# A change to a kernel

A Trainium2 kernel in raw Bass. Each change is traced through the code before it is run; then its result is given, and at the end why.

## The inputs

From the reference program:

~~~python
D_MODEL = 1024
BATCH = 1
SEQ = 1024
DEPTH = 1
DEC_BATCH = 8
DEC_SEQ = 8
PAST_LEN = 256
PAGE_SIZE = 128
MIX = D_MODEL
HEAD_DIM = 64
NSA_WIDTH = D_MODEL // 2
NSA_HEADS = NSA_WIDTH // HEAD_DIM
NSA_KV_HEADS = 2
NSA_GROUP = NSA_HEADS // NSA_KV_HEADS
NSA_BLOCK = 64
NSA_TOPK = 16
WINDOW = 512
N_NSA_KV = 6
DN_WIDTH = D_MODEL // 4
DN_HEADS = DN_WIDTH // HEAD_DIM
DN_DK = HEAD_DIM
DN_DV = HEAD_DIM
DN_CONV_W = 4
DN_CHUNK = 64
DN_CONV_DIM = 3 * DN_WIDTH
S5_WIDTH = D_MODEL - NSA_WIDTH - DN_WIDTH
S5_GROUP_CH = 16
S5_GROUPS = S5_WIDTH // S5_GROUP_CH
S5_STATE = 64
D_FF = 4 * D_MODEL
Q_BLOCK = 128
NORM_EPS = 1e-6
BIG = 1e9
NEG_INF = -1e30
SPLIT_WIDTHS = (NSA_WIDTH, N_NSA_KV * NSA_KV_HEADS * HEAD_DIM, NSA_HEADS * 3,
                3 * DN_WIDTH, DN_HEADS, DN_HEADS, DN_WIDTH, S5_WIDTH)
IN_WIDTH = sum(SPLIT_WIDTHS)
kernel_name = 'hymba_nsa_gdn_s5_decode_step'
~~~

The reference program's inputs, by name, type and shape:

~~~text
x_prompt: float32 [1, 1024, 1024]
x_sample: float32 [8, 8, 1024]
cache_nsa_kv: float32 [1, 20, 128, 4, 2, 64]
cache_win_kv: float32 [1, 8, 256, 2, 2, 64]
state_dn_conv: float32 [1, 8, 3, 768]
state_dn: float32 [1, 8, 4, 64, 64]
state_s5_re: float32 [1, 8, 16, 64]
state_s5_im: float32 [1, 8, 16, 64]
page_table: int32 [8, 2]
ln1: float32 [1, 1024]
ln2: float32 [1, 1024]
ln_f: float32 [1024]
w_in: float32 [1, 1024, 2592]
w_out: float32 [1, 1024, 1024]
nsa_wck: float32 [1, 2, 64]
nsa_wcv: float32 [1, 2, 64]
dn_conv_w: float32 [1, 768, 4]
dn_a_log: float32 [1, 4]
dn_dt_bias: float32 [1, 4]
dn_norm_w: float32 [1, 64]
s5_lambda_re: float32 [1, 16, 64]
s5_lambda_im: float32 [1, 16, 64]
s5_log_step: float32 [1, 16]
s5_b_re: float32 [1, 16, 64, 16]
s5_b_im: float32 [1, 16, 64, 16]
s5_c_re: float32 [1, 16, 16, 64]
s5_c_im: float32 [1, 16, 16, 64]
s5_d: float32 [1, 256]
s5_w_glu: float32 [1, 256, 256]
mlp_up: float32 [1, 1024, 4096]
mlp_down: float32 [1, 4096, 1024]
~~~

## The kernel

This version passes the check below. Parts that the changes do not touch are left out, as marked.

~~~python
from contextlib import ExitStack
import numpy as np
import concourse.bass as bass
from concourse import mybir
P = 128
F32 = mybir.dt.float32
F32R = mybir.dt.float32r
I32 = mybir.dt.int32
ALU = mybir.AluOpType
ACT = mybir.ActivationFunctionType
AX = mybir.AxisListType
D = 1024
KT = D // P
SEQ = 1024
NB, NQ = 8, 8
TOK = SEQ + NB * NQ
TILES = SEQ // P + 1
ROWS = [P] * (TILES - 1) + [NB * NQ]
TS = TILES - 1
PADT = TILES * P
# ... lines 21 to 79 left out
    same = (p // 8 == i // 8) & (p < 64) & (i < 64)
# ... lines 81 to 96 left out
    at, cols = 0, []
# ... lines 98 to 104 left out
        self.eng, self.sem, self.n = eng, sem, 0
# ... lines 106 to 111 left out
def two_names(nc, stack, name, shape, **place):
    with nc.sbuf_tensor(f"{name}_raw", shape, F32, **place) as raw:
        pass
    return raw, stack.enter_context(nc.sbuf_tensor(f"{name}_lo", shape, F32R, **place))
def norm_transpose(nc, m, name, gain, outT, source, load):
    with ExitStack() as ctx:
        sb = lambda n, s: ctx.enter_context(nc.sbuf_tensor(f"{name}_{n}", s, F32))
        sem = m.sem
# ... lines 120 to 134 left out
        with nc.Block() as block:
# ... lines 136 to 151 left out
            def _(act):
# ... lines 153 to 159 left out
                def split(t):
                    n = ROWS[t]
                    act.wait_ge(evacuated, 2 * (t + 1))
                    act.activation(hiT[:, :, t * P:t * P + n], whole[:, t % 2, :, :n], ACT.Copy).then_inc(hi_made, 1)
# ... lines 164 to 175 left out
            def _(dve):
                link = Link(dve, vec)
                def subtract(t):
                    n = ROWS[t]
                    dve.wait_ge(hi_made, t + 1)
                    dve.tensor_tensor(loT[:, :, t * P:t * P + n], whole[:, t % 2, :, :n], hiT[:, :, t * P:t * P + n],
                                      ALU.subtract).then_inc(lo_made, 1)
# ... lines 183 to 192 left out
                for t in range(TILES):
                    n = ROWS[t]
                    dve.wait_ge(squared, t + 1)
                    dve.tensor_scalar(stat[:n, 1, t:t + 1], stat[:n, 0, t:t + 1], 1.0 / D, EPS,
                                      ALU.mult, ALU.add).then_inc(var_ready, 1)
# ... lines 198 to 222 left out
class InputNorm:
    def __init__(self, nc, m, stack, slots, xn, junk, gain):
        self.m, self.slots, self.xn, self.junk, self.gain = m, slots, xn, junk, gain
        sem = lambda n: m.sem(f"ln1_{n}")
# ... lines 227 to 252 left out
    def scalar(self, act, round_weights):
# ... lines 254 to 256 left out
        act.activation(self.gain, m.ps[:, 4:6, :].rearrange("p a n -> p (a n)"), ACT.Copy).then_inc(self.gain_made, 1)
        for t in range(TILES + 2):
# ... lines 259 to 263 left out
            if t >= 2:
                h = t - 2
                act.wait_ge(self.turned, h + 1)
                act.activation(m.hT2[0][:, :, h * P:h * P + ROWS[h]], self.banks(h), ACT.Copy).then_inc(self.hi_made, 1)
            if t == 3:
                round_weights(0)
    def vector(self, dve, rest_of_weights):
        link = Link(dve, self.vec)
        stat = self.stat
        def low(t):
            cols = slice(t * P, t * P + ROWS[t])
            dve.wait_ge(self.hi_made, t + 1)
            dve.tensor_tensor(self.m.hT2[1][:, :, cols], self.banks(t), self.m.hT2[0][:, :, cols], ALU.subtract).then_inc(self.lo_made, 1)
        def variance(t):
            n = ROWS[t]
            dve.wait_ge(self.squared, t + 1)
            dve.tensor_scalar(stat[:n, 1, t:t + 1], stat[:n, 0, t:t + 1], 1.0 / D, EPS, ALU.mult, ALU.add).then_inc(self.var_ready, 1)
# ... lines 281 to 323 left out
def project(nc, m, name, chunks, widths, units, evacuation, feature, banks=range(8), side=None, evac=None,
            preload=None, out_by_dve=False, out_by_act=False):
    side = side or {}
    with ExitStack() as ctx:
        sem = lambda n: m.sem(f"{name}_{n}")
        NC, W, BANKS = len(chunks), KT * max(widths), len(banks)
# ... lines 330 to 335 left out
        hi, lo = (ctx.enter_context(nc.sbuf_tensor(f"{name}_{n}", [P, 2, W], F32R)) for n in ("whi", "wlo"))
        hi_made, lo_made, product = (sem(n) for n in ("hi_made", "lo_made", "product"))
        evac = evac or [sem("evac_act"), sem("evac_dve")]
        ends = [max(u for u, unit in enumerate(units) if unit[0] == c) + 1 for c in range(NC)]
# ... lines 340 to 346 left out
        with nc.Block() as block:
# ... lines 348 to 359 left out
            def _(act):
                def round_weights(c):
                    act.wait_ge(w_loaded, 16 * (c + 1))
                    if c >= 2:
                        act.wait_ge(product, ends[c - 2])
                    n = KT * widths[c]
                    act.activation(hi[:, c % 2, :n], raw[:, :n], ACT.Copy).then_inc(hi_made, 1)
# ... lines 367 to 377 left out
            def _(dve):
                def rest_of_weights(c):
                    dve.wait_ge(hi_made, c + 1)
                    n = KT * widths[c]
                    dve.tensor_tensor(lo[:, c % 2, :n], raw[:, :n], hi[:, c % 2, :n], ALU.subtract).then_inc(lo_made, 1)
# ... lines 383 to 413 left out
TOKEN_ORDER = (3, 0, 1, 2)
def token_projection(nc, m, tokens):
# ... lines 416 to 419 left out
    def evacuation(eng, scalar, u):
        i, t = units[u]
        rows, c = ROWS[t], TOKEN_ORDER[i]
        src, dst = m.ps[:rows, banks[u % 7], :width], tokens[:rows, t, width * c:width * (c + 1)]
# ... lines 424 to 443 left out
def query_projection(nc, m):
    with ExitStack() as ctx:
# ... lines 446 to 452 left out
        squares, sums = m.dnx[:, 0:4, 0:TOK], m.dnx[:, 4, 0:TOK]
        qp_evac = [m.sem("qp_evac_act"), m.sem("qp_evac_dve")]
        loaded, tap, conv_made, silu_made = (m.sem(f"conv_{n}") for n in ("loaded", "tap", "made", "silu"))
        def evacuation(eng, scalar, u):
            c, n = units[u]
            o, w = GROUPS_N[n]
            for g in range(G):
                half, scale = slice(64 * g, 64 * g + 64), 0.125 * 2.0 ** (4 * g + c + 1)
                src, dst = m.ps[half, u % 8, :w], m.qT[half, c, o:o + w]
# ... lines 462 to 475 left out
        def take_sums(dve):
            dve.wait_ge(sums_turned, 1)
            dve.wait_ge(norm_filled, 1)
            for t0, t1, n in ((0, TS, P), (TS, TILES, NB * NQ)):
# ... lines 480 to 483 left out
                dst = m.qk_norm[:n, t0:t1, :].rearrange("p t (f x) -> p t f x", f=4)
                dve.tensor_scalar(dst[:, :, 0:2], src[:, :, 0:2, 0:2], 1e-6, 64.0, ALU.add, ALU.mult).then_inc(sums_made, 1)
                dve.tensor_scalar(dst[:, :, 2:4], src[:, :, 2:4, 0:2], 1e-6, None, ALU.add).then_inc(sums_made, 1)
# ... lines 487 to 524 left out
        def scalar(act, u):
# ... lines 526 to 533 left out
            if u == 8:
                act.wait_ge(conv_made, 5)
                for g, (o, w) in enumerate(GROUPS_N):
                    act.wait_ge(summed, g + 1)
                    act.activation(sums[:, o:o + w], m.ps[:, 4 + g, :w], ACT.Copy).then_inc(sums_kept, 1)
        project(nc, m, "qp", m.w_in[:4], [P] * 4, units, evacuation, True,
                side={"gpsimd": load, "sync": load_next, "vector": vector, "scalar": scalar, "tensor": tensor}, evac=qp_evac, preload=m.query_raw)
def feature_and_s5(nc, m):
    with ExitStack() as ctx:
# ... lines 543 to 547 left out
        s5 = S5(nc, m, ctx, evac)
# ... lines 549 to 557 left out
        def evacuation(eng, scalar, u):
# ... lines 559 to 561 left out
            if c < 2:
                dst = s5.uT[:, c, :, o // 8:(o + w) // 8]
                src = src.rearrange("p (b t) -> p t b", t=8)
            elif n < 2:
                dst = m.dnx[:, c - 2, 3 + o:3 + o + w]
            else:
                dst, part = m.dnx[:, c - 2, 3 + o:3 + SEQ], src[:, :SEQ - o]
# ... lines 569 to 572 left out
                dst = m.dnx[:, c - 2, 3 + SEQ:].rearrange("p (b s) -> p b s", b=NB)[:, :, 3:]
                src = src[:, SEQ - o:].rearrange("p (b s) -> p b s", b=NB)
            return eng.activation(dst, src, ACT.Copy) if scalar else eng.tensor_copy(dst, src)
        def stores(sp, evac):
            s5.store(sp)
# ... lines 578 to 582 left out
            sp.wait_ge(s5.stored, 32)
        def gpsimd(pool, _):
            norm.pad(pool)
            pool.dma_start(m.convbuf[:], m.state_conv).then_inc(conv_in, 16)
            s5.load(pool)
            pool.wait_ge(norm.normed, 6)
            pool.memset(m.dnx[:, :, 0:3], 0.0).then_inc(conv_put, 1)
            pool.wait_ge(conv_in, 16)
            pool.wait_ge(conv_put, 1)
# ... lines 592 to 598 stand in the diff
                pool.tensor_copy(m.conv_last[:, f], m.dnx[:, f, SEQ:SEQ + 3]).then_inc(conv_kept, 1)
                pool.tensor_copy(m.convbuf[:, f], m.dnx[:, f, 3 + SEQ:].rearrange("p (b s) -> p b s", b=NB)[:, :, NQ:NQ + 3]
                                 ).then_inc(conv_kept, 1)
        project(nc, m, "fp", m.w_in[10:FEAT] + m.w_in[4:10], [P] * 8, units, evacuation, True, banks,
                {"sync": stores, "gpsimd": gpsimd, "scalar": s5.scalar, "vector": s5.vector, "tensor": s5.tensor, "sync_first": lambda sp, _: norm.load(sp),
                 "scalar_before": norm.scalar, "vector_before": norm.vector,
                 "tensor_first": lambda pe, _: norm.spread_gain(pe), "tensor_before": turn}, evac, m.feat_raw, out_by_act=True)
STORES_OF_INPUT = 2 + 1 + 1 + NB + 1 + 2
# ... lines 607 to 612 stand in the diff
    def __init__(self, nc, m, stack, u_out):
        self.m, self.u_out = m, u_out
        M, N = self.M, self.NBLK
        sb = lambda n, s: stack.enter_context(nc.sbuf_tensor(f"s5_{n}", s, F32))
        flat = m.mixT[:].rearrange("p k n -> p (k n)")
        self.ba = flat[:, 0:4096].rearrange("p (r k m n) -> p r k m n", r=2, k=self.T, m=M)
        self.ca = flat[:, 4096:8192].rearrange("p (r k m n) -> p r k m n", r=2, k=self.T, m=M)
        self.z, self.tmp = (flat[:, o:o + 2048].rearrange("p (r m n) -> p r m n", r=2, m=M) for o in (0, 2048))
        self.table_b = flat[:, 8192:8704].rearrange("p (m n) -> p m n", m=M)
        self.gelu, self.sigm = (flat[:, o:o + 2 * TOK].rearrange("p (c n) -> p c n", c=2) for o in (0, 2 * TOK))
        self.uT = m.uT[:].rearrange("p c (t b) -> p c t b", t=self.T)
        self.bat = sb("bat", [P, 2, self.T, 2, P])
        bat = self.bat[:].rearrange("p r k c n -> p (r k c n)")
        self.t1, self.t2 = (bat[:, o:o + 1792].rearrange("p (k m n) -> p k m n", k=7, m=M) for o in (0, 1792))
        self.tb = bat[:, 0:2048].rearrange("p (c t n) -> p c t n", c=2, t=self.T)
        self.hp = sb("hp", [P, 2, M, self.COLS])
        hp = self.hp[:].rearrange("p r m n -> p (r m n)")
        self.hold_t = hp[:, 0:2048].rearrange("p (k m n) -> p k m n", k=self.T, m=M)
# ... lines 631 to 649 stand in the diff
    LOADS = 5 + 8
    def load(self, pool):
        m = self.m
        at, w = CONST_AT["quarter"]
        for dst, src in ((self.par[:], m.a["s5_par"]), (self.dvec[:], m.a["s5_d"]), (self.h0[:], m.a["s5_h0"]),
                         (self.wglu[:], m.a["w_glu"]), (self.quarter[:], m.const[:, at:at + w])):
            pool.dma_start(dst, src).then_inc(self.loaded, 16)
        for dst, src in ((self.bw, m.a["s5_b"]), (self.cw, m.a["s5_c"])):
# ... lines 658 to 675 stand in the diff
        act.activation(v[:, self.DT, 0:8], self.par[:, self.LS], ACT.Exp).then_inc(self.e1, 1)
        act.activation(self.cw[:, 1], self.cw[:, 1], ACT.Copy, scale=-1.0).then_inc(self.neg_made, 1)
        act.wait_ge(self.e2, 1)
        act.activation(v[:, self.MAG], v[:, self.T0], ACT.Exp).then_inc(self.e1, 1)
        act.wait_ge(self.trig_in, 1)
        act.activation(v[:, self.COS], v[:, self.RC], ACT.Sin).then_inc(self.trig, 1)
        act.activation(v[:, self.SIN], v[:, self.RS], ACT.Sin).then_inc(self.trig, 1)
    def scalar(self, act, u):
        m = self.m
        if u == 0:
            self.scalar_params(act)
        if u in (7, 8):
            for f in range(4 * (u - 7), 4 * (u - 7) + 4):
# ... lines 689 to 698 stand in the diff
                act.wait_ge(self.yprod, f + 1)
                dst = self.gelu[:, ct, :].rearrange("p (c e) -> p e c", e=self.T)[:, ps[0]:ps[0] + n, :]
                act.activation(dst, m.ps[:, f % 5, :n * self.COLS].rearrange("p (e c) -> p e c", e=n),
                               ACT.Gelu_apprx_tanh).then_inc(self.gelu_made, 1)
        if u == 19:
            for g, (o, w) in enumerate(GROUPS_N):
                act.wait_ge(self.glu, g + 1)
                act.activation(self.sigm[:, :, o:o + w], m.ps[:, 2 * (g % 2):2 * (g % 2) + 2, :w], ACT.Sigmoid).then_inc(self.sig_made, 1)
    def vector(self, dve, u):
# ... lines 708 to 710 left out
            self.powers(dve)
            self.input_matrix(dve)
        if u == 3:
            self.input_powers(dve)
        if u == 6:
            self.output_powers(dve)
# ... lines 717 to 725 stand in the diff
                dve.wait_ge(self.sig_made, g + 1)
                dve.tensor_tensor(self.m.mixT[:, 6:8, o:o + w], self.gelu[:, :, o:o + w], self.sigm[:, :, o:o + w],
                                  ALU.mult).then_inc(self.mix_made, 1)
    def angles(self, dve):
        v, par, tt, link = self.v, self.par, dve.tensor_tensor, self.link
        DT, TH, K, RS, RC, T0, T1, T2 = (self.DT, self.TH, self.K, self.RS, self.RC, self.T0, self.T1, self.T2)
# ... lines 732 to 736 left out
        link(dve.tensor_scalar(v[:, K], v[:, TH], 1.0 / (2 * np.pi), 12582912.0, ALU.mult, ALU.add))
        link(dve.tensor_scalar(v[:, K], v[:, K], 12582912.0, None, ALU.subtract))
# ... lines 739 to 741 left out
        link(dve.scalar_tensor_tensor(v[:, T1], v[:, K], -c1, v[:, TH], ALU.mult, ALU.add))
        link(dve.scalar_tensor_tensor(v[:, T1], v[:, K], -c2, v[:, T1], ALU.mult, ALU.add))
        link(dve.scalar_tensor_tensor(v[:, T1], v[:, K], -c3, v[:, T1], ALU.mult, ALU.add))
# ... lines 745 to 750 left out
    def powers(self, dve):
        v, ak, at, tt, link, M = self.v, self.ak, self.at, dve.tensor_tensor, self.link, self.M
        dve.wait_ge(self.trig, 2)
        dve.wait_ge(self.e1, 2)
        for ri, part in ((0, self.COS), (1, self.SIN)):
# ... lines 756 to 772 left out
        v, par, tt, link, bb, ba = self.v, self.par, dve.tensor_tensor, self.link, self.bb, self.ba
# ... lines 774 to 791 left out
        for ri, (x, y, op) in enumerate(((0, 1, ALU.subtract), (1, 0, ALU.add))):
# ... lines 793 to 797 left out
        tt, link, t1, t2, ba = dve.tensor_tensor, self.link, self.t1, self.t2, self.ba
        n = self.T - 1
        b = lambda ri: self.over_k(self.bb[:, ri], n)
        for ri, op in ((0, ALU.subtract), (1, ALU.add)):
# ... lines 802 to 808 left out
        T, ca, cw, t, tt, link = self.T, self.ca, self.cw, self.hold_t, dve.tensor_tensor, self.link
        c = lambda ri: self.over_k(cw[:, ri], T)
        dve.wait_ge(self.neg_made, 1)
        for ri, op in ((0, ALU.add), (1, ALU.subtract)):
# ... lines 813 to 818 left out
    def phases(self, dve):
        v, tt, link, cs, M, N, ta, tb = self.v, dve.tensor_tensor, self.link, self.cs, self.M, self.NBLK, self.table_a, self.table_b
        link(dve.tensor_copy(cs[:, 0, :, 0:1], v[:, self.COS, 8:16].unsqueeze(2)))
        link(dve.tensor_copy(cs[:, 1, :, 0:1], v[:, self.SIN, 8:16].unsqueeze(2)))
        n = 1
        while n < N:
            cn, sn = (cs[:, ri, :, n - 1:n].to_broadcast([P, M, n]) for ri in range(2))
            tt(ta[:, :, :n], cs[:, 1, :, :n], sn, ALU.mult)
            tt(tb[:, :, :n], cs[:, 0, :, :n], sn, ALU.mult)
            tt(cs[:, 0, :, n:2 * n], cs[:, 0, :, :n], cn, ALU.mult)
            link(tt(cs[:, 1, :, n:2 * n], cs[:, 1, :, :n], cn, ALU.mult))
            tt(cs[:, 0, :, n:2 * n], cs[:, 0, :, n:2 * n], ta[:, :, :n], ALU.subtract)
            last = tt(cs[:, 1, :, n:2 * n], cs[:, 1, :, n:2 * n], tb[:, :, :n], ALU.add)
            n *= 2
            if n < N:
# ... lines 834 to 849 stand in the diff
        link(tt(z[:, 1], z[:, 1], tmp[:, 1], ALU.subtract))
        for ri in range(2):
            for mm in range(M):
# ... lines 853 to 858 stand in the diff
        tt(tmp[:, 0], z[:, 1], cs[:, 1], ALU.mult)
        tt(h[:, 1], z[:, 0], cs[:, 1], ALU.mult)
        link(tt(tmp[:, 1], z[:, 1], cs[:, 0], ALU.mult))
        dve.memset(hp[:, :, :, 0:1], 0.0)
        tt(h[:, 0], h[:, 0], tmp[:, 0], ALU.subtract)
        link(tt(h[:, 1], h[:, 1], tmp[:, 1], ALU.add))
# ... lines 865 to 886 stand in the diff
            dve.scalar_tensor_tensor(self.tb[:, ct, 0, :], self.m.ident[:], self.dvec[:, ct:ct + 1], self.tb[:, ct, 0, :],
                                     ALU.mult, ALU.add).then_inc(self.tb_ready, 1)
    def tensor(self, pe, u):
        m, T = self.m, self.T
        if u in (7, 8):
            pe.wait_ge(self.bb_made, 1)
            pe.wait_ge(self.ba_made, 1)
            for f in range(4 * (u - 7), 4 * (u - 7) + 4):
                if f >= 4:
                    pe.wait_ge(self.bat_out, f - 3)
                for i in range(4):
                    q = 4 * f + i
                    ri, k, ct = q // (2 * T), q // 2 % T, q % 2
                    last = pe.transpose(m.ps[:, f % 4, i * P:(i + 1) * P],
                                        self.ba[:, ri, k, 4 * ct:4 * ct + 4, :].rearrange("p m n -> p (m n)"), m.ident[:])
                last.then_inc(self.turned, 1)
# ... lines 903 to 911 stand in the diff
                        for q in range(4):
                            mm = 4 * ct + q
                            rhs = self.ca[:, ri, lo - 1:hi - 1, mm, :] if lo else self.cw[:, ri, mm, :]
# ... lines 915 to 928 stand in the diff
                self.outputs(pe, f, ct, ps).then_inc(self.yprod, 1)
        if u == 19:
            pe.wait_ge(self.gelu_made, len(self.FILLS))
            for g, (o, w) in enumerate(GROUPS_N):
                if g >= 2:
                    pe.wait_ge(self.sig_made, g - 1)
                for co in range(2):
                    for kt in range(2):
# ... lines 937 to 952 stand in the diff
        for e, p in enumerate(ps):
            for t in range(p + 1):
                pe.matmul(bank[:, e * n:(e + 1) * n], self.tb[:, ct, t, :], self.uT[:, ct, p - t, :],
                          start=e == 0 and t == 0, stop=False, skip_group_check=True)
        for e, p in enumerate(ps):
            for ri in range(2):
                for q in range(4):
                    last = pe.matmul(bank[32 * q:32 * q + 32, e * n:(e + 1) * n], self.ca[:, ri, p, 4 * ct + q, :],
                                     self.hp[:, ri, 4 * ct + q, :], start=False, stop=ri == 1, skip_group_check=True)
        return last
class DeltaGates:
# ... lines 964 to 967 left out
        sb = lambda n, s: stack.enter_context(nc.sbuf_tensor(f"dg_{n}", s, F32))
# ... lines 969 to 976 left out
        sem = lambda n: m.sem(f"dg_{n}")
        self.evac = [sem("evac_act"), sem("evac_dve")]
        self.loaded, self.zeroed, self.vec, self.zsilu = sem("loaded"), sem("zeroed"), sem("vec"), sem("zsilu")
        self.x_ready, self.ex_ready, self.lnin, self.ln_ready, self.g_ready, self.sums, self.sums_out, self.gexp = (
            sem(n) for n in ("x_ready", "ex_ready", "lnin", "ln_ready", "g_ready", "sums", "sums_out", "gexp"))
    def load(self, pool):
        m = self.m
        for dst, src in ((self.alog, m.a_log), (self.dtb, m.dt_bias), (self.normw, m.norm_w)):
            pool.dma_start(dst, src).then_inc(self.loaded, 16)
# ... lines 986 to 1003 left out
    def scalar(self, act, u):
        m, gate = self.m, self.gate
        if u == 10:
# ... lines 1007 to 1012 left out
            act.activation(self.t2, m.small[:, :, 28:32], ACT.Exp, scale=-1.0).then_inc(self.ex_ready, 1)
# ... lines 1014 to 1023 left out
    def vector(self, dve, u):
# ... lines 1025 to 1042 left out
        if u == 14:
# ... lines 1044 to 1048 left out
            dve.tensor_tensor(self.gm, gate[:64, GG, TS, :].unsqueeze(1).to_broadcast([64, NB, H]),
                              C["seq_row"][:64, :].unsqueeze(2).to_broadcast([64, NB, H]), ALU.mult).then_inc(self.g_ready, 1)
        if u == 17:
# ... lines 1052 to 1056 left out
            dve.tensor_tensor(gate[:, T0], gate[:, self.GL], gate[:, self.GC], ALU.subtract).then_inc(self.sums_out, 1)
# ... lines 1058 to 1060 left out
        gate, C, bank = self.gate, self.C, self.m.ps[:, 7, :]
# ... lines 1062 to 1071 left out
def delta_net(nc, m):
    with ExitStack() as ctx:
        sb = lambda n, s: ctx.enter_context(nc.sbuf_tensor(f"dn_{n}", s, F32))
        sem = lambda n: m.sem(f"dn_{n}")
# ... lines 1076 to 1104 left out
        T, U32 = sb("T", [P, 2, 2, H, 32]), sb("U32", [P, 2, H, 32])
# ... lines 1106 to 1154 left out
        with nc.Block() as block:
# ... lines 1156 to 1182 left out
            def _(pool):
# ... lines 1184 to 1188 left out
                def scale(j):
# ... lines 1190 to 1202 left out
                def pack(j):
# ... lines 1204 to 1209 left out
                    pool.tensor_tensor(B[:n, :lv, i], ATc[:n, i].unsqueeze(1).to_broadcast([n, lv, H, 32]),
                                       mask.unsqueeze(2).to_broadcast([n, lv, H, 32]), ALU.mult).then_inc(b_ready, 1)
# ... lines 1212 to 1247 left out
            def _(act):
                def features_of(j):
# ... lines 1250 to 1256 left out
                    act.activation(featT[:, 0:4, :n], heads(m.ps[:, high, :])[:, :, :n], ACT.Copy).then_inc(feat_out, 1)
                    act.activation(featT[:, 4:6, :n], heads(m.ps[:, low, :])[:, 0:2, :n], ACT.Copy).then_inc(feat_out, 1)
                    act.activation(qgT[:, j % DEEP, :, :n], heads(m.ps[:, low, :])[:, 2:4, :n], ACT.Copy).then_inc(feat_out, 1)
# ... lines 1260 to 1265 left out
                def take_w(j):
                    n = rows_in(j)
                    act.wait_ge(wprod, j + 1)
                    act.activation(wT[:, :, :n], heads(m.ps[:, W0, :])[:, 0:2, :n], ACT.Copy, scale=-1.0).then_inc(w_ready, 1)
                def take_v(j):
# ... lines 1271 to 1276 left out
                    act.activation(vnew[:n, :], m.ps[:n, W0, :256], ACT.Copy).then_inc(v_ready, 1)
                def take_u(p, s):
# ... lines 1279 to 1282 left out
                    if s < SMALL_LEVELS:
                        act.activation(U32[:n, :c], m.ps[:n, L0, :c * 128].rearrange("p (i h n) -> p i h n", i=c, h=H), ACT.Copy).then_inc(u_ready, 1)
                    elif s == SMALL_LEVELS:
                        for r in range(2):
                            rows = slice(64 * r + 32, 64 * r + 64)
                            last = act.activation(U32[rows], m.ps[rows, L0, :256].rearrange("p (i h n) -> p i h n", i=2, h=H), ACT.Copy)
                        last.then_inc(u_ready, 1)
                    else:
                        act.activation(U[64:128].rearrange("p i h n -> p (i h n)"), m.ps[64:128, L0, :], ACT.Copy).then_inc(u_ready, 1)
                def keep_diagonal(p):
# ... lines 1293 to 1297 left out
                    for q in range(2):
                        rows = slice(32 * q, 32 * q + 32)
# ... lines 1300 to 1307 left out
                def keep_rows(x, t):
                    act.wait_ge(fturn, x + 1)
                    act.activation(m.mixT[:, 4:6, t * P:t * P + ROWS[t]],
                                   heads(m.ps[:, L0 + x % 2, :])[:, 0:2, :ROWS[t]], ACT.Copy).then_inc(fout, 1)
# ... lines 1312 to 1344 left out
            def _(dve):
# ... lines 1346 to 1373 left out
                def decayed(j):
# ... lines 1375 to 1384 left out
                    for o, dst in ((0, AT[:n, j % 4, :, :n]), (1, aqkT[:n, j % DEEP, :, :n])):
                        dve.tensor_tensor(two(dst), banks[:, o, :, :, :n], two(decay_at(j)[:n, :, :n]), ALU.mult).then_inc(a_ready, 1)
# ... lines 1387 to 1389 left out
                    for q in range(n // 32):
                        rows = slice(32 * q, 32 * q + 32)
# ... lines 1392 to 1408 left out
                def level(p, s):
                    n, c = rows_in(PAIRS[p][0]), len(PAIRS[p])
                    if s == 0:
# ... lines 1412 to 1419 left out
                        dve.tensor_tensor(flat(T[:n, 0, :c]), eye, m.ps[:n, L0, :c * 128].rearrange("p (a n) -> p a n", n=32),
                                          ALU.subtract).then_inc(t_ready, 1)
# ... lines 1422 to 1424 left out
                    if s < SMALL_LEVELS:
                        dve.tensor_tensor(T[:n, :, :c], T[:n, :, :c], bank[:n, :, :c], ALU.subtract).then_inc(t_ready, 1)
# ... lines 1427 to 1435 left out
                def spread_blocks(p):
# ... lines 1437 to 1441 left out
                    for q in range(2):
                        rows = slice(32 * q, 32 * q + 32)
                        dve.tensor_copy(T64[rows, :, :, rows], T[rows, 0])
                    for q in range(2, 4):
                        rows = slice(32 * q, 32 * q + 32)
                        last = dve.tensor_copy(TT[rows, p % 2, :, :, rows], T[rows, 1])
                    last.then_inc(packed, 1)
                def finish_sums(p):
# ... lines 1450 to 1456 left out
                    dve.tensor_scalar(ms, ms, 1.0 / HD, EPS, ALU.mult, ALU.add).then_inc(osq, 1)
# ... lines 1458 to 1486 left out
                def next_sample(i):
                    dve.wait_ge(ss_prod, i + 1)
                    upd = m.ps[:, W0, :].rearrange("p (b c n) -> p b c n", b=2, c=2)
                    for h in range(H):
                        half = slice(64 * (h % 2), 64 * (h % 2) + 64)
                        blk = Ss[half, 2 * i:2 * i + 2, h // 2, half]
                        dve.tensor_tensor(blk, blk, upd[half, :, h // 2, half], ALU.add).then_inc(ss_ready, 1)
# ... lines 1494 to 1542 left out
            def _(pe):
# ... lines 1544 to 1586 left out
                def lower(p, s):
# ... lines 1588 to 1593 left out
                    for i, j in enumerate(PAIRS[p]):
                        for h in range(H):
                            at = (i * H + h) * 32
                            if s < SMALL_LEVELS:
                                for q in range(rows_in(j) // 32):
                                    rows = slice(32 * q, 32 * q + 32)
# ... lines 1600 to 1609 left out
                def joined(p, s):
# ... lines 1611 to 1613 left out
                    for i, j in enumerate(PAIRS[p]):
                        for h in range(H):
                            at = (i * H + h) * 32
                            if s < SMALL_LEVELS:
                                for q in range(rows_in(j) // 32):
                                    rows = slice(32 * q, 32 * q + 32)
                                    pe.matmul(m.ps[rows, L1, at:at + 32], T[rows, 1, i, h, :], U32[rows, i, h, :], start=True, stop=True)
                                for q in range(rows_in(j) // 32):
                                    rows = slice(32 * q, 32 * q + 32)
# ... lines 1623 to 1779 left out
def key_prep(nc, m, held, sample):
# ... lines 1781 to 1789 left out
    with ExitStack() as ctx:
        sb = lambda n, s: ctx.enter_context(nc.sbuf_tensor(f"prep_{n}", s, F32))
        sem = lambda n: m.sem(f"prep_{n}")
# ... lines 1793 to 1795 left out
        with nc.Block() as block:
            @block.sync
            def _(sp):
# ... lines 1799 to 1801 left out
                for name, dst in (("gate_sel", m.gsel[:].rearrange("p h r n -> p (h r n)")), ("sdist", m.sdist[:].rearrange("p h n -> p (h n)")),
                                  ("sdist_cmp", m.scmp[:].rearrange("p h n -> p (h n)")), ("sslope", m.sslope[:])):
                    at, w = CONST_AT[name]
                    sp.dma_start(dst, m.const[:, at:at + w]).then_inc(m.sample_tables, 16)
# ... lines 1806 to 1824 left out
            def _(act):
                act.activation(m.small[:, :, 0:24], m.small[:, :, 0:24], ACT.Sigmoid).then_inc(gates, 1)
                for j, (_, dst, tiles) in enumerate(jobs):
                    act.wait_ge(turned, j + 1)
                    act.activation(dst[:, tiles[0] * P:tiles[0] * P + 512], m.ps[:, j, :], ACT.Copy).then_inc(out, 1)
            @block.vector
            def _(dve):
                dve.wait_ge(turned, 5)
                for c, dst in enumerate((m.kselT, m.kwinT)):
                    dve.tensor_copy(dst[:, SEQ:TOK], m.ps[:, 4, c * P:c * P + 64]).then_inc(out, 1)
# ... lines 1835 to 1840 left out
def prompt_attention(nc, m):
    with ExitStack() as ctx:
        sb = lambda n, s: ctx.enter_context(nc.sbuf_tensor(f"pa_{n}", s, F32))
        sem = lambda n: m.sem(f"pa_{n}")
# ... lines 1845 to 1850 left out
        PTN, TURNS = 6, 3
# ... lines 1852 to 1861 left out
        RING, LAG = 4, 2
# ... lines 1863 to 1897 left out
        def wait_for_copy(eng, st):
            if by_dve(st):
                eng.wait_ge(pt_dve, (st + 1) // 3)
            else:
                eng.wait_ge(pt_act, st + 1 - (st + 1) // 3)
        def schedule(e):
# ... lines 1904 to 1906 left out
            parts = max((k + 1) // 2, (n + TURNS - 1) // TURNS)
            return [(range(min(k, 2 * j), min(k, 2 * j + 2)), range(n * j // parts, n * (j + 1) // parts)) for j in range(parts)]
        ROUNDS = range(len(UNITS) + LAG)
        with nc.Block() as block:
# ... lines 1911 to 1915 left out
            def _(pe):
# ... lines 1917 to 1926 left out
                def multiply(e, k):
                    i, r = UNITS[e]
                    st = first_group[e] + k
                    if k == 0 and r == 0 and i:
                        pe.wait_ge(o_out, i)
                    wait_for_copy(pe, st)
                    for s, (_, values) in enumerate(groups(e)[k]):
                        for g in range(G):
                            last = pe.matmul(m.ps[64 * g:64 * g + 64, 7, r * P:(r + 1) * P], values[:, g * HD:(g + 1) * HD],
                                             PT[:, st % PTN, (2 * s + g) * P:(2 * s + g + 1) * P], start=k + s == 0, stop=False,
                                             skip_group_check=True)
# ... lines 1938 to 1943 left out
                def turn(e, k):
                    st = first_group[e] + k
# ... lines 1946 to 1948 left out
                    if st >= TURNS:
                        wait_for_copy(pe, st - TURNS)
# ... lines 1951 to 1991 left out
            def _(dve):
                link = Link(dve, vec)
                def rows(e, j):
# ... lines 1995 to 2014 left out
                def scale(e):
# ... lines 2016 to 2019 left out
                def copy(st):
                    dve.wait_ge(turned, st + 1)
                    if st >= PTN:
                        dve.wait_ge(pv_step, st - PTN + 1)
                    dve.tensor_copy(PT[:, st % PTN, :], m.ps[:, 4 + st % TURNS, :]).then_inc(pt_dve, 1)
# ... lines 2025 to 2045 left out
                def cmp_scale():
# ... lines 2047 to 2053 left out
                    dve.tensor_tensor(flat, flat, total.unsqueeze(2).to_broadcast([P, TS * 8, 16]), ALU.mult).then_inc(cmp_scaled, 1)
                dve.wait_ge(loaded, 16 * len(m.prompt_tables))
                for e in ROUNDS:
                    for n, (js, ks) in enumerate(schedule(e)):
# ... lines 2058 to 2062 left out
                        for k in ks:
                            st = first_group[e - LAG] + k
# ... lines 2065 to 2080 left out
            def _(act):
# ... lines 2082 to 2091 left out
                def copy(st):
                    act.wait_ge(turned, st + 1)
# ... lines 2094 to 2100 left out
                for e in ROUNDS:
                    for js, ks in schedule(e):
                        for k in ks:
                            st = first_group[e - LAG] + k
# ... lines 2105 to 2120 left out
def sample_attention(nc, m):
    with ExitStack() as ctx:
        sb = lambda n, s: ctx.enter_context(nc.sbuf_tensor(f"sa_{n}", s, F32))
        sem = lambda n: m.sem(f"sa_{n}")
# ... lines 2125 to 2146 left out
        with nc.Block() as block:
# ... lines 2148 to 2153 left out
            def _(pe):
# ... lines 2155 to 2198 left out
                for it, (g, h) in enumerate(items):
# ... lines 2200 to 2220 left out
                    args = dict(stop=False, skip_group_check=True)
# ... lines 2222 to 2224 left out
                    for a in range(PAGES):
                        for at, pages, col in ((a, ck, 384), (2 + a, cw, 128)):
                            for b in range(4):
                                rows = slice(32 * b, 32 * b + 32)
# ... lines 2229 to 2233 left out
            def _(act):
# ... lines 2235 to 2250 left out
                def keep_out(h):
                    act.wait_ge(out_turned, h + 1)
                    dst = m.mixT[:, 0:4, SEQ + 32 * h:SEQ + 32 * h + 32].rearrange("p r (b q) -> p r b q", b=4)
# ... lines 2254 to 2274 left out
            def _(dve):
# ... lines 2276 to 2286 left out
                def rows(it):
# ... lines 2288 to 2321 left out
def project_and_mlp(nc, m):
    with ExitStack() as ctx:
        sb = lambda n, s, dt=F32: ctx.enter_context(nc.sbuf_tensor(f"mlp_{n}", s, dt))
        sem = lambda n: m.sem(f"mlp_{n}")
# ... lines 2326 to 2353 left out
        units, rank, ends, seen = [], [], {}, {"op": 0, "up": 0, "down": 0}
# ... lines 2355 to 2372 left out
        with nc.Block() as block:
            @block.sync
            def _(sp):
# ... lines 2376 to 2386 left out
                for i, t in enumerate(TILE_ORDER):
                    sp.wait_ge(y_ready, i + 1)
                    dst = m.o["y_p"][t * P:(t + 1) * P, :] if t < TS else m.o["y_s"]
# ... lines 2390 to 2473 left out
            def _(dve):
# ... lines 2475 to 2480 left out
                def rest_of_mix(t):
                    dve.wait_ge(mix_hi, t + 1)
                    dst = lo_of[:, :, cols(t)] if t < TS else hi_of[:, :, TOK:PADT]
# ... lines 2484 to 2515 left out
                def rest_of_hidden(u):
# ... lines 2517 to 2519 left out
                    part, hi = rect[:, (rank[u] - 1) % 2, :w], hid_hi[:, g % 2, f, o:o + w]
# ... lines 2521 to 2657 left out
        def sem(name):
            if name in stored:
                return stored[name]
            live.append(nc.alloc_semaphore(name))
            return live[-1]
# ... lines 2663 to 2666 left out
        m.sem = sem
        keep = lambda n, s: ctx.enter_context(nc.sbuf_tensor(n, s, F32))
        m.ps = ctx.enter_context(nc.psum_tensor("ps", [P, 8, 512], F32))
# ... lines 2670 to 2728 left out
def host_inputs(i):
# ... lines 2730 to 2757 left out
    for g in range(16):
        rows, ch = slice((g % 2) * 64, (g % 2) * 64 + 64), slice((g % 8) * 16, (g % 8) * 16 + 16)
        for ri, part in enumerate(("re", "im")):
# ... lines 2761 to 2807 left out
~~~

## The check

Each version is built for the chip and then run in the instruction-level simulator with its race detector on. The run must end, and the outputs must be finite and agree with the reference within bounds. A version can fail by a data race, a semaphore race, a deadlock, NaN or inf, wrong values, a read of memory that it has not written, or a refusal by the build. The simulator fills memory that was never written with NaN and refuses most reads of bytes that still belong to an earlier tile.

## Change 1, to the kernel above

~~~diff
--- before.py
+++ after.py
@@ -592,7 +592,6 @@
             for f in range(6):
                 pool.tensor_copy(m.dnx[:, f, 3 + SEQ:].rearrange("p (b s) -> p b s", b=NB)[:, :, 0:3],
                                  m.convbuf[:, f]).then_inc(conv_put, 1)
-            s5.pool(pool)
             pool.wait_ge(conv_put, 7)
             for f in range(6):
                 pool.wait_ge(evac[0], 3 * (f + 2) + 3)
@@ -607,6 +606,8 @@
 class S5:
     M, T, NBLK = 8, 8, SEQ // 8
     COLS = TOK // 8
+    HEAD = 512 - 3 * COLS
+    REST = COLS - HEAD
     LR, LI, LS = range(3)
     (DT, MAG, TH, K, RS, RC, COS, SIN, AR, AI, DEN, FR, FI, T0, T1, T2) = range(16)
     FILLS = [(ct, ps) for ct in range(2) for ps in ((0, 1, 2), (3, 4, 5), (6, 7))]
@@ -631,19 +632,19 @@
         self.par, self.dvec, self.wglu = sb("par", [P, 3, M]), sb("d", [P, 2]), sb("wglu", [P, 2, 256])
         self.bw, self.cw, self.bb = sb("bw", [P, 2, M, 32]), sb("cw", [P, 2, M, 32]), sb("bb", [P, 2, M, 32])
         self.table_a = self.bw[:].rearrange("p r m n -> p (r m n)").rearrange("p (m n) -> p m n", m=M)
-        self.taps_sb = self.bw[:].rearrange("p r m n -> p (r m n)").rearrange("p (a n) -> p a n", n=32)
         self.h0, self.quarter = sb("h0", [P, 2, M, NB]), sb("quarter", [P, 4])
         self.v, self.ak = sb("v", [P, 16, 16]), sb("ak", [P, 2, self.T, M])
         self.at = sb("at", [P, 2, 4, M])
         self.cs = sb("cs", [P, 2, M, N])
         self.fin_p, self.fin_s, self.st = sb("fin_p", [P, M, 2]), sb("fin_s", [P, M, 2, NB]), sb("st", [P, 2, M, NB])
+        self.st2 = sb("st2", [P, 2, M, NB])
         sem = lambda n: m.sem(f"s5_{n}")
         self.loaded, self.vec, self.e1, self.e2 = (sem(n) for n in ("loaded", "vec", "e1", "e2"))
         self.trig_in, self.trig, self.neg_made = sem("trig_in"), sem("trig"), sem("neg_made")
         self.ak_made, self.bb_made, self.ba_made, self.ca_made = (sem(n) for n in ("ak_made", "bb_made", "ba_made", "ca_made"))
         self.turned, self.bat_out, self.cs_made = sem("turned"), sem("bat_out"), sem("cs_made")
-        self.taps, self.taps_out, self.tb_made, self.tb_ready = (sem(n) for n in ("taps", "taps_out", "tb_made", "tb_ready"))
-        self.g_prod, self.g_read, self.gs_prod, self.gs_read = (sem(n) for n in ("g_prod", "g_read", "gs_prod", "gs_read"))
+        self.taps, self.tb_made, self.tb_ready = (sem(n) for n in ("taps", "tb_made", "tb_ready"))
+        self.g_prod, self.g_read = sem("g_prod"), sem("g_read")
         self.h_ready, self.yprod, self.fin_ready = sem("h_ready"), sem("yprod"), sem("fin_ready")
         self.stored, self.gelu_made, self.glu, self.sig_made = (sem(n) for n in ("stored", "gelu_made", "glu", "sig_made"))
         self.mix_made = sem("mix_made")
@@ -658,18 +659,14 @@
             for q in range(4):
                 pool.dma_start(dst[:, :, q::4, :], src[:, :, q::4, 32 * q:32 * q + 32]).then_inc(self.loaded, 16)
     def store(self, sp):
-        sp.wait_ge(self.fin_ready, 2)
+        sp.wait_ge(self.fin_ready, 1)
+        sp.wait_ge(self.g_read, 1)
         sp.dma_start(self.m.o["s5_p"], self.fin_p[:]).then_inc(self.stored, 16)
         sp.dma_start(self.m.o["s5_s"], self.fin_s[:]).then_inc(self.stored, 16)
     def over_k(self, x, n):
         return x.unsqueeze(1).to_broadcast([P, n, self.M, 32])
     def power(self, ri, lo, hi):
         return self.ak[:, ri, lo - 1:hi - 1, :].unsqueeze(3).to_broadcast([P, hi - lo, self.M, 32])
-    def pool(self, pool):
-        pool.wait_ge(self.taps_out, 1)
-        pool.wait_ge(self.gs_prod, 1)
-        pool.tensor_tensor(self.tb.rearrange("p c t (q n) -> p (c t) q n", q=4), self.taps_sb.unsqueeze(2).to_broadcast([P, 16, 4, 32]),
-           self.quarter[:].unsqueeze(1).unsqueeze(3).to_broadcast([P, 16, 4, 32]), ALU.mult).then_inc(self.tb_made, 1)
     def scalar_params(self, act):
         v = self.v
         act.wait_ge(self.loaded, 16 * self.LOADS)
@@ -689,10 +686,13 @@
                 act.wait_ge(self.turned, f + 1)
                 act.activation(self.bat[:].rearrange("p r k c n -> p (r k c n)")[:, 512 * f:512 * f + 512], m.ps[:, f % 4, :],
                                ACT.Copy).then_inc(self.bat_out, 1)
-        if u == 11:
+        if u == 12:
             act.wait_ge(self.taps, 1)
-            act.wait_ge(self.cs_made, 1)
-            act.activation(self.taps_sb.rearrange("p a n -> p (a n)"), m.ps[:, 4, :], ACT.Copy).then_inc(self.taps_out, 1)
+            blocks = self.tb.rearrange("p c t (q n) -> p (c t) q n", q=4)
+            for q in range(4):
+                last = act.activation(blocks[:, :, q, :], m.ps[:, 4, :].rearrange("p (a n) -> p a n", n=32), ACT.Copy,
+                                      scale=self.quarter[:, q:q + 1])
+            last.then_inc(self.tb_made, 1)
         if u == 16:
             for f, (ct, ps) in enumerate(self.FILLS):
                 n = len(ps)
@@ -717,9 +717,11 @@
         if u == 7:
             self.phases(dve)
         if u == 9:
+            self.sample_decay(dve)
+            self.block_sums(dve)
+        if u == 12:
             self.states(dve)
         if u == 13:
-            self.sample_states(dve)
             self.skip_terms(dve)
         if u == 20:
             for g, (o, w) in enumerate(GROUPS_N):
@@ -834,16 +836,35 @@
                 link(last)
         last.then_inc(self.cs_made, 1)
         dve.wait_ge(self.cs_made, 1)
-    def states(self, dve):
-        tt, link, z, tmp, hp, cs, M, N = dve.tensor_tensor, self.link, self.z, self.tmp, self.hp, self.cs, self.M, self.NBLK
-        g = self.m.ps[:, 0:4, :].rearrange("p m (r c n) -> p r c m n", r=2, c=2)
-        split = lambda x: x.rearrange("p (c m) n -> p c m n", c=2)
+    def sums_at(self, ri, ct, blocks):
+        ps, lo, hi = self.m.ps, blocks.start, blocks.stop
+        c = 2 * ri + ct
+        if c < 3:
+            return [(ps[:, 0:4, c * self.COLS + lo:c * self.COLS + hi], lo, hi)]
+        tail = ps[:, 4, 0:4 * self.REST].rearrange("p (m n) -> p m n", m=4)
+        parts = [(ps[:, 0:4, 3 * self.COLS + lo:3 * self.COLS + min(hi, self.HEAD)], lo, self.HEAD)] if lo < self.HEAD else []
+        start = max(lo, self.HEAD)
+        return parts + [(tail[:, :, start - self.HEAD:hi - self.HEAD], start, hi)]
+    def sample_decay(self, dve):
+        tt, link, st, M = dve.tensor_tensor, self.link, self.st, self.M
+        a8 = lambda ri: self.ak[:, ri, self.T - 1, :].unsqueeze(2).to_broadcast([P, M, NB])
+        for ri, op in ((0, ALU.subtract), (1, ALU.add)):
+            tt(st[:, ri], self.h0[:, 0], a8(ri), ALU.mult)
+            link(tt(self.st2[:, ri], self.h0[:, 1], a8(1 - ri), ALU.mult))
+            link(tt(st[:, ri], st[:, ri], self.st2[:, ri], op))
+    def block_sums(self, dve):
+        tt, link, z, tmp, cs, M, N = dve.tensor_tensor, self.link, self.z, self.tmp, self.cs, self.M, self.NBLK
+        prompt, sample = slice(0, N), slice(N, self.COLS)
         dve.wait_ge(self.g_prod, 1)
         dve.wait_ge(self.bat_out, 8)
-        tt(split(z[:, 0]), g[:, 0], split(cs[:, 0]), ALU.mult)
-        tt(split(tmp[:, 0]), g[:, 1], split(cs[:, 1]), ALU.mult)
-        tt(split(z[:, 1]), g[:, 1], split(cs[:, 0]), ALU.mult)
-        last = tt(split(tmp[:, 1]), g[:, 0], split(cs[:, 1]), ALU.mult)
+        for dst, ri, phase in ((z[:, 0], 0, cs[:, 0]), (tmp[:, 0], 1, cs[:, 1]), (z[:, 1], 1, cs[:, 0]), (tmp[:, 1], 0, cs[:, 1])):
+            for ct in range(2):
+                for src, lo, hi in self.sums_at(ri, ct, prompt):
+                    tt(dst[:, 4 * ct:4 * ct + 4, lo:hi], src, phase[:, 4 * ct:4 * ct + 4, lo:hi], ALU.mult)
+        for ri in range(2):
+            for ct in range(2):
+                for src, _, _ in self.sums_at(ri, ct, sample):
+                    last = tt(self.fin_s[:, 4 * ct:4 * ct + 4, ri, :], src, self.st[:, ri, 4 * ct:4 * ct + 4, :], ALU.add)
         last.then_inc(self.g_read, 1)
         dve.wait_ge(self.g_read, 1)
         tt(z[:, 0], z[:, 0], tmp[:, 0], ALU.add)
@@ -853,6 +874,8 @@
                 mag = self.v[:, self.MAG, 8 + mm:9 + mm].to_broadcast([P, N])
                 last = dve.tensor_tensor_scan(z[:, ri, mm, :], mag, z[:, ri, mm, :], 0.0, ALU.mult, ALU.add)
         link(last)
+    def states(self, dve):
+        tt, link, z, tmp, hp, cs, N = dve.tensor_tensor, self.link, self.z, self.tmp, self.hp, self.cs, self.NBLK
         dve.wait_ge(self.ca_made, 1)
         h = hp[:, :, :, 1:N + 1]
         tt(h[:, 0], z[:, 0], cs[:, 0], ALU.mult)
@@ -865,22 +888,6 @@
         dve.tensor_copy(self.fin_p[:], hp[:, :, :, N].rearrange("p r m -> p m r")).then_inc(self.fin_ready, 1)
         dve.wait_ge(self.fin_ready, 1)
         dve.tensor_copy(hp[:, :, :, N:], self.h0[:]).then_inc(self.h_ready, 1)
-    def sample_states(self, dve):
-        tt, link, st, M = dve.tensor_tensor, self.link, self.st, self.M
-        a8 = lambda ri: self.ak[:, ri, self.T - 1, :].unsqueeze(2).to_broadcast([P, M, NB])
-        g = self.m.ps[:, 0:4, 0:32].rearrange("p m (r c b) -> p r c m b", r=2, c=2)
-        dve.wait_ge(self.gs_prod, 1)
-        for ri, op in ((0, ALU.subtract), (1, ALU.add)):
-            tt(st[:, 0], self.h0[:, 0], a8(ri), ALU.mult)
-            link(tt(st[:, 1], self.h0[:, 1], a8(1 - ri), ALU.mult))
-            link(tt(st[:, 0], st[:, 0], st[:, 1], op))
-            last = tt(self.fin_s[:, :, ri, :].rearrange("p (c m) b -> p c m b", c=2), g[:, ri],
-                      st[:, 0].rearrange("p (c m) b -> p c m b", c=2), ALU.add)
-            if ri == 0:
-                link(last)
-        last.then_inc(self.gs_read, 1)
-        dve.wait_ge(self.gs_read, 1)
-        dve.tensor_copy(self.st[:, 0, 0, 0:1], self.st[:, 0, 0, 0:1]).then_inc(self.fin_ready, 1)
     def skip_terms(self, dve):
         dve.wait_ge(self.tb_made, 1)
         for ct in range(2):
@@ -903,9 +910,10 @@
         if u == 10:
             pe.wait_ge(self.bat_out, 8)
             pe.wait_ge(self.u_out[0], 6)
-            self.products(pe, slice(0, self.NBLK), self.NBLK).then_inc(self.g_prod, 1)
-        if u == 11:
+            self.products(pe).then_inc(self.g_prod, 1)
+        if u == 12:
             pe.wait_ge(self.ca_made, 1)
+            pe.wait_ge(self.g_read, 1)
             for ct in range(2):
                 for lo, hi in ((0, 1), (1, T)):
                     for ri in range(2):
@@ -915,14 +923,9 @@
                             last = pe.matmul(m.ps[32 * q:32 * q + 32, 4, (ct * T + lo) * 32:(ct * T + hi) * 32], self.bb[:, ri, mm, :], rhs,
                                              start=ri == 0, stop=ri == 1, skip_group_check=True)
             last.then_inc(self.taps, 1)
-        if u == 12:
-            pe.wait_ge(self.g_read, 1)
-            self.products(pe, slice(self.NBLK, self.COLS), NB).then_inc(self.gs_prod, 1)
         if u == 16:
             pe.wait_ge(self.h_ready, 1)
             pe.wait_ge(self.tb_ready, 2)
-            pe.wait_ge(self.gs_read, 1)
-            pe.wait_ge(self.taps_out, 1)
             for f, (ct, ps) in enumerate(self.FILLS):
                 if f >= 5:
                     pe.wait_ge(self.gelu_made, f - 4)
@@ -937,16 +940,20 @@
                         last = pe.matmul(m.ps[:, 2 * (g % 2) + co, :w], self.wglu[:, kt, co * P:co * P + P],
                                          self.gelu[:, kt, o:o + w], start=kt == 0, stop=kt == 1)
                 last.then_inc(self.glu, 1)
-    def products(self, pe, blocks, n):
-        for ri in range(2):
-            for ct in range(2):
-                for t in range(self.T):
-                    for q in range(4):
-                        rows = slice(32 * q, 32 * q + 32)
-                        at = (2 * ri + ct) * n
-                        last = pe.matmul(self.m.ps[:, q, at:at + n], self.bat[rows, ri, self.T - 1 - t, ct, :],
-                                         self.uT[rows, ct, t, blocks], start=t == 0, stop=t == self.T - 1,
-                                         skip_group_check=True)
+    def products(self, pe):
+        ps, args = self.m.ps, dict(skip_group_check=True)
+        for c in range(4):
+            ri, ct = c // 2, c % 2
+            n = self.COLS if c < 3 else self.HEAD
+            for t in range(self.T):
+                ends = dict(start=t == 0, stop=t == self.T - 1)
+                for q in range(4):
+                    rows = slice(32 * q, 32 * q + 32)
+                    last = pe.matmul(ps[:, q, c * self.COLS:c * self.COLS + n], self.bat[rows, ri, self.T - 1 - t, ct, :],
+                                     self.uT[rows, ct, t, 0:n], **ends, **args)
+                rows = slice(32 * c, 32 * c + 32)
+                last = pe.matmul(ps[:, 4, c * self.REST:(c + 1) * self.REST], self.bat[rows, 1, self.T - 1 - t, 1, :],
+                                 self.uT[rows, 1, t, self.HEAD:self.COLS], **ends, **args)
         return last
     def outputs(self, pe, f, ct, ps):
         bank, n = self.m.ps[:, f % 5, :], self.COLS
~~~

### Trace

1. Hunks, in order.
   - gpsimd side: `s5.pool(pool)` removed.
   - S5 constants: COLS = 1088//8 = 136, so `HEAD` = 512-408 = 104 and `REST` = 32.
   - `__init__`: `taps_sb` goes; `st2` comes (2·8·8 fp32 = 512 bytes a partition); semaphores taps_out, gs_prod, gs_read go.
   - `store`: waits fin_ready 1 and g_read 1. `pool` method removed.
   - ACT: taps copy moves from u 11 to u 12, four masked copies from bank 4 into `tb`, then tb_made.
   - DVE: u 9 runs `sample_decay` and `block_sums`; u 12 `states`; u 13 `skip_terms` only.
   - `sums_at`, `sample_decay`, `block_sums` new; `sample_states` removed.
   - PE: products (banks 0-4) at u 10; taps (bank 4) at u 12 after g_read; two waits dropped at u 16.
   - `products` rewritten.

2. Product columns. For c=0 bank q holds 0:136, c=1 136:272, c=2 272:408, and c=3 with n=104 holds 408:512. Each bank is exactly full at 512 fp32. Bank 4 gets `c * self.REST:(c + 1) * self.REST`: 0:32, 32:64, 64:96, 96:128. Its operands are `bat[rows, 1, T-1-t, 1]` and `uT[rows, 1, t, 104:136]` with rows 32c. That is the remainder of ri=1, ct=1 for state q=c, so the 32 columns continue the 104.

3. Do the start flags disturb another group? The Trainium skill's PSUM page says `first_mm` clears bits, not data, over the whole bank on the written quadrants. In bank q, the group c runs t=0..7 before c+1 starts, so c=0 has stopped when c=1 clears. In bank 4 the same holds: eight matmuls of group c, then group c+1. No two groups are open in one bank.

4. Bank 4 is now written from row tiles 0, 32, 64 and 96 in turn, and that page warns that different row tiles may not write one bank and quadrant at once. Take the boundary c=0, t=7 to c=1, t=0: bank 4 from rows 0 (32 columns), then rows 0/32/64/96 into banks 0-3 (136 columns each), then bank 4 from rows 32. The last must follow the 136-column matmul on its own row tile, which itself was issued after the 32-column one. Matmuls start and end in program order per the TensorE page, so 136 columns of streaming separate the two writes. The same spacing holds at c=1→2 and c=2→3.

5. Who used bank 4 before u 10? `gain` reads 4:6 in the norm stage, ahead of the projection. Transposes at u 7 and 8 use `f % 4`, banks 0-3, and products wait `bat_out` 8. The unit banks are on a left-out line; the passing code wrote banks 0-3 at u 10 and bank 4 at u 11, and its outputs at u 16 cover banks 0-4 while the DVE and ACT read them across intervening units. The new span on bank 4 starts one unit earlier; no printed access lies there.

6. `sums_at` by hand. c=0 prompt: `ps[:, 0:4, 0:128]`. c=2 sample: 272+128 to 272+136 = 400:408. c=3 prompt: lo=0 gives 408:512 as blocks 0:104, then start=104 gives tail 0:24 as 104:128. c=3 sample: lo=128 is not below 104, parts is empty, tail 24:32. All shapes are [128,4,n], matching `dst[:, 4 * ct:4 * ct + 4, lo:hi]`. Every byte read was written by a product. Each DVE op has one PSUM input.

7. The rotation tuple: z0 = g_re·cos, tmp0 = g_im·sin, z1 = g_im·cos, tmp1 = g_re·sin, identical to the removed four lines. The state index 4·ct+q equals the old `(c m)` split.

8. Sample states. ri=0: st0 = h0re·a8re − h0im·a8im; ri=1: st1 = h0re·a8im + h0im·a8re. `st[:, ri]` is written, `st2[:, ri]` is linked behind it, and the combining op is linked too, so the reads in `block_sums` follow completion. Then fin_s = sum + st for each (ri, ct), all 8 states and both parts. `ak` and `h0` are needed at u 9 rather than u 13: `ak` comes from `powers`, called before `input_matrix` in an earlier vector step, and `h0` is one of the loads `scalar_params` awaits before `e1`, which `powers` waits on.

9. Does `z` survive from u 9 to u 12? z is flat 0:2048 of mixT. `ba` overlays it, but `dve.wait_ge(self.bat_out, 8)` puts all transposes first. `gelu` overlays it too, but ACT writes that at u 16 after yprod, which follows h_ready at the end of `states`. The scans end in `link(last)`, so `states` reads finished data. The ca_made wait, now first in `states`, still guards `hp` against `hold_t`.

10. Removed waits. gs_read protected banks 0-3 from outputs: now every read ends with g_read, awaited by the PE at u 12. taps_out protected bank 4: now ACT's read precedes tb_made, which `skip_terms` awaits before tb_ready, and the PE waits tb_ready 2. gs_prod protected `bat` from the `tb` overwrite: ACT waits `taps`, incremented after the PE had passed g_read, itself after g_prod. ACT's cs_made wait guarded `bw`/`table_a`, no longer written there. The PE wait for g_read also keeps taps from overwriting bank 4's tail.

11. The masked copies. `blocks[:, :, q, :]` is [128,16,32], source [128,16,32], scale `quarter[:, q:q+1]`. Over q=0..3 this fills all 2048 words of `tb`, equal to the old tensor_tensor. The ScalarE page allows scale as a [128,1] pointer and reading PSUM; `quarter` was among the loads ACT awaited. Writing tb after ACT's own `bat` copies is ordered through bat_out and taps. `tb_made` sits on the fourth copy, and ACT is FIFO.

12. Store. Old fin_ready reached 2; the only printed increment left is the fin_p copy, giving 1, and `states` also waits 1. g_read is on the last fin_s add, so both DMA sources are complete.

13. Can a cycle form? DVE u 9 waits g_prod from PE u 10, as in the passing version. PE u 12 waits g_read from u 9. ACT u 12 waits taps of PE u 12; DVE u 13 waits tb_made of ACT u 12; PE u 16 waits DVE u 12 and 13. `states` at u 12 needs only the DVE's own increments. With 3 column groups a chunk, u 12 opens chunk 4; where ACT calls `round_weights(4)` is left out, and the passing DVE at u 9 already blocks on a PE step inside its own chunk, so weights appear to be prepared ahead.

14. Pool. Without `s5.pool` it proceeds to `conv_put` 7 and `evac[0]` 3(f+2)+3, from 9 to 24. Those waits cover the dnx chunks and convbuf reads; it needed the removed waits only for tb.

15. Weighing. The riskiest new accesses are the row-tile writes to bank 4, spaced by the same-row 136-column matmul, and the `tb` write over `bat`, closed by `act.wait_ge(self.taps, 1)`. Residual doubt lies in the left-out unit loop and in space for 512 bytes. A pass is the forecast.

Verdict before the run: it passes the check (chance of passing: 84 in 100).

### Result

The version failed with a data race.

~~~text
PsumBankConflict: PSUM bank conflict (core 0): PE WRITE(ps) and the earlier PE WRITE(ps) both use PSUM bank 4, partitions 0-31, and nothing orders them: the earlier instruction is PE instruction #416 and engine PE is only synchronized with PE instructions through #328. PSUM collision: two Tensor Engine matmuls from different row tiles (stationary operands at SBUF partitions 0 and 32, tiling mode 32x128) write the same PSUM bank quadrant (partitions 0-127 and 0-127) without ordering. The PE array runs different row tiles of one tiling mode concurrently; on trn2 this is NRT error 1004 (PSUM_COLLISION) at 4 or more fp32 columns per matmul and silently wrong sums at 1-2 columns.
Prior Instruction I-1138 :  PE Matmult out=[dt.float32@ps_set+2048:[[4096, 128], [1, 32]]] in=[dt.float32@uT_set+2144:[[2176, 32], [1, 32]], dt.float32@s5_bat_set+2176:[[4096, 32], [1, 128]]] start_tensor_calc=False stop_tensor_calc=True tile_size=(32, 128) tile_position=(0, 0) 
Current Instruction I-1143 :  PE Matmult out=[dt.float32@ps_set+2080:[[4096, 128], [1, 32]]] in=[dt.float32@uT_set+70824:[[2176, 32], [1, 32]], dt.float32@s5_bat_set+135040:[[4096, 32], [1, 128]]] start_tensor_calc=True stop_tensor_calc=False tile_size=(32, 128) tile_position=(32, 0) 
~~~

## Trying a fix

The earlier instruction writes `ps_set+2048`, bank 4 columns 0:32, from row tile 0: in `products`, the tail matmul of c=0, t=7. The current one writes +2080, columns 32:64, from row tile 32: c=1, t=0. The tail line `ps[:, 4, c * self.REST:(c + 1) * self.REST]` with `rows = slice(32 * c, 32 * c + 32)` set this off: bank q keeps row tile 32q, but bank 4 meets all four. Step 4 saw the hazard but took the streaming between the writes for ordering; queue order does not order different row tiles. The same slip stands at c=1→2 and 2→3. A repair needs a completion wait or an explicit drain at all three boundaries while all four groups share bank 4. Counting groups on `g_prod` supplies it within one bank; the DVE must then wait for four.

~~~diff
--- before.py
+++ after.py
@@ -856,5 +856,5 @@
         tt, link, z, tmp, cs, M, N = dve.tensor_tensor, self.link, self.z, self.tmp, self.cs, self.M, self.NBLK
         prompt, sample = slice(0, N), slice(N, self.COLS)
-        dve.wait_ge(self.g_prod, 1)
+        dve.wait_ge(self.g_prod, 4)
         dve.wait_ge(self.bat_out, 8)
         for dst, ri, phase in ((z[:, 0], 0, cs[:, 0]), (tmp[:, 0], 1, cs[:, 1]), (z[:, 1], 1, cs[:, 0]), (tmp[:, 1], 0, cs[:, 1])):
@@ -946,4 +946,6 @@
             ri, ct = c // 2, c % 2
             n = self.COLS if c < 3 else self.HEAD
+            if c:
+                pe.wait_ge(self.g_prod, c)
             for t in range(self.T):
                 ends = dict(start=t == 0, stop=t == self.T - 1)
@@ -955,4 +957,6 @@
                 last = pe.matmul(ps[:, 4, c * self.REST:(c + 1) * self.REST], self.bat[rows, 1, self.T - 1 - t, 1, :],
                                  self.uT[rows, 1, t, self.HEAD:self.COLS], **ends, **args)
+            if c < 3:
+                last.then_inc(self.g_prod, 1)
         return last
     def outputs(self, pe, f, ct, ps):
~~~

Each group's last tail matmul raises `g_prod`, and the next group waits for that count, so bank 4 changes row tile only after completion. Three increments in `products` plus the caller's one make four, which the DVE awaits. Each PE wait counts only earlier increments, so no cycle arises, and no memory is added. The remaining risk is a later fault hidden by this one, such as the moved waits at u 12 against the left-out unit loop. Chance of passing: 86 in 100.

The patched version passed the check.

The run confirms that counted completion waits between the groups end the reported conflict, and no second fault appeared; the patched version was not run on a chip. The patch cures the fault and keeps the change. Its wait at the head of each group also holds back four matmuls to banks 0-3; before the first tail matmul would do. "A repair needs a completion wait" holds only while groups from different row tiles share bank 4, and an explicit drain would serve as well.

## Why change 1 failed

The rule comes from the Trainium skill's PSUM page: different row tiles may not write one bank and quadrant at once, and software must synchronize them. Before the change each bank took its products from one row tile, `self.m.ps[:, q, at:at + n]` with rows 32q, so queue order sufficed. On trn2 such a collision is an error; whether these two writes would overlap in time was not run.

The trace in hindsight. Step 4 found the pair and the warning, then closed it with "Matmuls start and end in program order per the TensorE page". Start and end order is not absence of overlap: the same page shows different row tiles starting about 4 ns apart. Its conclusion, "so 136 columns of streaming separate the two writes", takes issue order and spacing for completion: nothing in the code makes the later write wait until the earlier one has finished. Its last sentence, "The same spacing holds at c=1→2 and c=2→3", is also wrong at c=2→3, where n is `HEAD` and the matmuls in between have 104 columns.

In the failing version the printed `products` has neither `then_inc` nor `wait_ge` inside its loops; that was visible before the run. The patched version puts both there.

Step 15 named the right place as riskiest but called it spaced. Step 3's bit argument holds as far as it goes; it does not bear on collisions.

To carry over. When matmuls contracting over different row tiles of one tiling mode are given one PSUM bank and quadrant, look for a completion wait or an explicit drain between them; program order or intervening matmuls to other banks do not supply that order to the checker.
